# A change to a kernel

A Trainium2 kernel in Tile. Each change is traced through the code before it is run; then its result is given, and at the end why.

## The inputs

From the reference program:

~~~python
D_MODEL = 1024
BATCH = 1
SEQ = 512
DEPTH = 1
DEC_BATCH = 8
DEC_SEQ = 4
PAST_LEN = 256
PAGE_SIZE = 128
D_CONV = 512
CONV_WIDTH = 3
N_HEADS = 8
HEAD_DIM = 64
D_ATTN = N_HEADS * HEAD_DIM
Q_BLOCK = 128
N_GROUPS = 4
EXPERTS_PER_GROUP = 4
N_EXPERTS = N_GROUPS * EXPERTS_PER_GROUP
TOP_K = 2
D_EXPERT = 512
LN_EPS = 1e-5
DEEPNORM_ALPHA = (2 * DEPTH) ** 0.25
DEEPNORM_BETA = (8 * DEPTH) ** -0.25
N_IN = 3 * D_CONV + 3 * D_ATTN + N_HEADS + 2 * D_MODEL
SPLIT_POINTS = (D_CONV, 2 * D_CONV, 3 * D_CONV,
                3 * D_CONV + D_ATTN, 3 * D_CONV + 2 * D_ATTN, 3 * D_CONV + 3 * D_ATTN,
                3 * D_CONV + 3 * D_ATTN + N_HEADS, 3 * D_CONV + 3 * D_ATTN + N_HEADS + D_MODEL)
kernel_name = 'hybrid_conv_fox_hmoe_decode_step'
_drawn_inputs = setup_inputs
def setup_inputs(seed: int = 0) -> dict:
    key = jax.random.key(seed)
    ks = jax.random.split(key, 24)
    n_pages = PAST_LEN // PAGE_SIZE
    n_used = DEC_BATCH * n_pages
    n_pool = n_used + (n_used + 3) // 4
    f32 = jnp.float32
    nrm = lambda k, shape, s: jax.random.normal(k, shape, f32) * s
    page_table = jax.random.permutation(ks[0], n_pool)[:n_used].reshape(DEC_BATCH, n_pages).astype(jnp.int32)
    return {
        'x_prompt': nrm(ks[1], (BATCH, SEQ, D_MODEL), 1.0),
        'x_sample': nrm(ks[2], (DEC_BATCH, DEC_SEQ, D_MODEL), 1.0),
        'cache_k': nrm(ks[3], (DEPTH, n_pool, PAGE_SIZE, N_HEADS, HEAD_DIM), 1.0),
        'cache_v': nrm(ks[4], (DEPTH, n_pool, PAGE_SIZE, N_HEADS, HEAD_DIM), 1.0),
        'cache_logf': jax.nn.log_sigmoid(3.0 + nrm(ks[5], (DEPTH, n_pool, PAGE_SIZE, N_HEADS), 1.0)),
        'state_conv': nrm(ks[6], (DEPTH, DEC_BATCH, CONV_WIDTH - 1, D_CONV), 0.5),
        'page_table': page_table,
        'w_in': nrm(ks[7], (DEPTH, D_MODEL, N_IN), D_MODEL ** -0.5),
        'b_f': 3.0 + nrm(ks[8], (DEPTH, N_HEADS), 0.5),
        'conv_w': nrm(ks[9], (DEPTH, CONV_WIDTH, D_CONV), 0.5),
        'w_conv_out': nrm(ks[10], (DEPTH, D_CONV, D_MODEL), D_CONV ** -0.5),
        'w_attn_out': nrm(ks[11], (DEPTH, D_ATTN, D_MODEL), D_ATTN ** -0.5),
        'w_o': nrm(ks[12], (DEPTH, D_MODEL, D_MODEL), DEEPNORM_BETA * D_MODEL ** -0.5),
        'ln1_g': 1.0 + nrm(ks[13], (DEPTH, D_MODEL), 0.05),
        'ln1_b': nrm(ks[14], (DEPTH, D_MODEL), 0.02),
        'w_group': nrm(ks[15], (DEPTH, D_MODEL, N_GROUPS), D_MODEL ** -0.5),
        'w_router': nrm(ks[16], (DEPTH, D_MODEL, N_EXPERTS), D_MODEL ** -0.5),
        'w1': nrm(ks[17], (DEPTH, N_EXPERTS, D_MODEL, D_EXPERT), D_MODEL ** -0.5),
        'w3': nrm(ks[18], (DEPTH, N_EXPERTS, D_MODEL, D_EXPERT), D_MODEL ** -0.5),
        'w2': nrm(ks[19], (DEPTH, N_EXPERTS, D_EXPERT, D_MODEL), DEEPNORM_BETA * D_EXPERT ** -0.5),
        'ln2_g': 1.0 + nrm(ks[20], (DEPTH, D_MODEL), 0.05),
        'ln2_b': nrm(ks[21], (DEPTH, D_MODEL), 0.02),
    }
def setup_inputs(seed=0):
    import zlib
    import numpy as np
    out = dict(_drawn_inputs(seed))
    spreads = {}
    factors = {'cache_logf': 4.753, 'ln2_b': 2.755}
    for name, (base, spread) in spreads.items():
        noise = np.random.default_rng([zlib.crc32(name.encode()), seed]).standard_normal(out[name].shape)
        drawn = base * np.exp(spread * noise) if base else spread * noise
        out[name] = __import__('jax').numpy.asarray(drawn.astype(out[name].dtype))
    for name, factor in factors.items():
        out[name] = (out[name] * factor).astype(out[name].dtype)
    return out
~~~

## The kernel

This version passes the check below. Parts that the changes do not touch are left out, as marked.

~~~python
from contextlib import ExitStack
import concourse.bass as bass
import concourse.tile as tile
from concourse import mybir
from concourse._compat import with_exitstack
from concourse.masks import make_identity
import concourse._compat as _compat
def _quiet(msg, *args, **kwargs):
    kwargs.pop("level", None)
_compat.warn_once_per_call_stack = _quiet
_compat.log.warn_once_per_call_stack = _quiet
F32 = mybir.dt.float32
F32R = mybir.dt.float32r
BF = mybir.dt.bfloat16
F16 = mybir.dt.float16
I32 = mybir.dt.int32
AF = mybir.ActivationFunctionType
ALU = mybir.AluOpType
AX = mybir.AxisListType.X
PSUM = bass.MemoryType.PSUM
D = 1024
NPR = 512
NSM = 32
T = NPR + NSM
HT = T // 2
NT = 5
NH = 8
HD = 64
PG = 128
NE = 16
NG = 4
EG = 4
NR = NG + NE
DE = 512
EPS = 1e-5
ALPHA = 2.0 ** 0.25
CAP = 96
BIG = 1.0e30
FAR = 1024.0
NRB = 2
NPRE = 6
UN0 = 2
SB = 3
NE0 = 2
TAIL = """add01 mean0- square0- add11 mean1- square1- add20 add21 mean2- square2- inverse0- factor0p norm_pool0-
# ... lines 46 to 48 left out
WB = 4
KC = 2
ORDER = (4, 0, 1, 2, 3)
RING = ["pre"] * NPRE + ["rawb"] * NRB + ["raw"] * 2 + ["half"] * 6
LAG = 2
MID = 4
FIRST = (1, 2, 3, 0, 4)
WARM = 8
HOLDO = 1
WS = 1
XF = 3
QK0 = 5
QK1 = 4
WX = 1
WU = 1
XW = 3
CW = 3
X1Q = "gggaa"
ACQ = "gggaa"
AQ0 = 3
PE0 = 2
P0 = 1000
PM = 2
ZPE = (3, 4)
AHEAD = 5
THR0 = 16
YB = 2
NXG = 3
VW = 260
LATE = (15, 16, 17)
ACTU = (13, 14)
C_XC, C_BG, C_CG, C_Q, C_K, C_V, C_FG, C_GA, C_GB = 0, 512, 1024, 1536, 2048, 2560, 3072, 3080, 4104
@with_exitstack
def layer_kernel(ctx: ExitStack, tc: tile.TileContext, i_, o_):
# ... lines 83 to 88 left out
    cf_rows = i_["cache_logf"].rearrange("l n p h -> (l n) (p h)")
    n_rows = ck_rows.shape[0]
    n_pool = cf_rows.shape[0]
    st_rows = i_["state_conv"].rearrange("l n r c -> (l n r) c")
    ptab = i_["page_table"]
# ... lines 94 to 112 left out
    def rows_of(t):
        return 128 if t < 4 else NSM
    x1d = tc.dram_tile([T, D], F32, name="x1d")
    acc = tc.dram_tile([T, D], F32, name="acc")
    cdr = tc.dram_tile([NH, NPR], F32, name="cdr")
    const = ctx.enter_context(tc.tile_pool(name="const", bufs=1))
    base_p = ctx.enter_context(tc.tile_pool(name="basep", bufs=1))
    psum = ctx.enter_context(tc.tile_pool(name="psum", bufs=1, space=PSUM))
    ph1 = ExitStack()
    p1 = ph1.enter_context(tc.tile_pool(name="p1", bufs=1))
    pha = ExitStack()
    pa = pha.enter_context(tc.tile_pool(name="pa", bufs=1, side="right"))
    def half(name, shape, dt=F32):
        return base_p.tile(shape, dt, name=name, tag="half", bufs=6)
    def halves_of(name, shape, dt=F32):
        return [half(f"{name}{a}", shape, dt) for a in range(2)]
    def ps_mm(name):
        return psum.tile([128, 2, 512], F32, name=name, tag="mm", bufs=2)
    def ps_s(name):
        return psum.tile([128, 512], F32, name=name, tag="s", bufs=2)
    def ps_t(name):
        return psum.tile([128, 4, 128], F32, name=name, tag="t", bufs=1)
    def ps_o(name):
        return psum.tile([128, 4, 128], F32, name=name, tag="o", bufs=1)
    def split(src, shape, name, eng=None):
        h = base_p.tile(shape, F32R, name=name + "h", tag="wh", bufs=WB)
        l = base_p.tile(shape, F32R, name=name + "l", tag="wl", bufs=WB)
        nc.scalar.activation(h, src, AF.Copy)
        (eng or nc.vector).tensor_sub(l, src, h.bitcast(F32))
        return h, l
    def mm3(out, ah, al, bh, bl, first, last):
        mm(out, al, bh, start=first, stop=False)
        mm(out, ah, bl, start=False, stop=False)
        return mm(out, ah, bh, start=False, stop=last)
    onesb = const.tile([128, 128], BF, name="onesb")
    nc.vector.memset(onesb, 1.0)
    wake = ps_s("wake")
    for a in range(WARM):
        mm(wake, onesb, onesb.unsqueeze(1).to_broadcast([128, 4, 128]), start=True, stop=True)
    ident = const.tile([128, 128], F32, name="ident")
    make_identity(nc, ident)
    def f8(name, dt=F32, shape=None):
        return p1.tile(shape or [128, 4, T], dt, name=name, tag="f8", bufs=5)
    def raw_tile(name, w=256):
        return base_p.tile([128, 8, w], F32, name=name, tag="raw", bufs=2)
    def raw_in(c0, name, w=256):
        r = raw_tile(name, w)
        raw_ins.append(nc.sync.dma_start(r, w_in[:, :, c0:c0 + w]))
        return r
    raw_ins = []
    xa = [f8(f"xa{a}", shape=[128, 2, D]) for a in range(3)]
    def x_in(t):
        n = rows_of(t)
        nc.sync.dma_start(xa[t // 2][:n, t % 2], x_p[t * 128:(t + 1) * 128, :] if t < 4 else x_s)
    x_in(0)
    rv = [raw_tile("wv0", VW)]
    for a in range(2):
        nc.sync.dma_start(rv[0][:, 4 * a:4 * a + 4], w_in[:, 4 * a:4 * a + 4, C_V:C_V + VW])
    x_in(1)
    x_in(2)
    x_in(3)
    x_in(4)
    rv.append(raw_in(C_V + VW, "wv1", VW))
    bfb = pa.tile([128, NH], F32, name="bfb")
    nc.gpsimd.dma_start(bfb, i_["b_f"].to_broadcast([128, NH]))
    cw = p1.tile([128, 3, 4], F32, name="cw")
    nc.gpsimd.dma_start(cw, i_["conv_w"].rearrange("l j (f p) -> p (l j) f", p=128),
                        allow_slow_non_contiguous=True)
    st_sb = p1.tile([16, 512], F32, name="st_sb", tag="stsb")
    nc.gpsimd.dma_start(st_sb, st_rows)
    ptb = pa.tile([128, 16], I32, name="ptb")
    nc.gpsimd.dma_start(ptb, ptab.rearrange("n j -> (n j)").unsqueeze(0).to_broadcast([128, 16]))
    pt16 = pa.tile([16, 1], I32, name="pt16")
    for j in range(2):
        nc.gpsimd.dma_start(pt16[8 * j:8 * j + 8, :], ptab[:, j:j + 1])
    wrr = const.tile([128, 8, NR], F32, name="wrr")
    nc.gpsimd.dma_start(wrr[:, :, :NG], w_g)
    nc.gpsimd.dma_start(wrr[:, :, NG:], w_r)
    gb = const.tile([128, 2, 8], F32, name="gb")
# ... lines 192 to 196 left out
    def x_feat(t):
        n = rows_of(t)
        cs = slice(t * 128, t * 128 + n)
        pm = [ps_t("xT"), ps_o("xT")]
        for k in range(8):
            nc.tensor.transpose(pm[k // 4][:, k % 4, :n], xa[t // 2][:n, t % 2, k * 128:(k + 1) * 128], ident[:n, :n])
        done = [nc.scalar.activation(xth[a][:, :, cs], pm[a][:, :, :n], AF.Copy) for a in range(2)]
        done += [nc.vector.tensor_sub(xtl[a][:, :, cs], pm[a][:, :, :n], xth[a][:, :, cs].bitcast(F32))
                 for a in range(2)]
        if t == NT - 1:
            for a in range(2):
                nc.vector.tensor_copy(smp[:, 4 * a:4 * a + 4], pm[a][:, :, :n])
        return done
    smp = pa.tile([128, 8, NSM], F32, name="smp")
    sel = const.tile([128, NSM], F32, name="sel")
    halves = [(0, slice(0, HT)), (1, slice(HT, T))]
    def sample_rows(name, smp, w_of, n, part):
        pm = ps_mm(name)
        for i in range(2):
            for c in range(4):
                k = 2 * c + i
                mm(pm[32 * c:32 * c + 32, 0, :n], smp[:, k], w_of(k), start=i == 0, stop=i == 1,
                   skip_group_check=True)
        nc.scalar.activation(part[:, :n], pm[:, 0, :n], AF.Copy)
        mm(pm[:NSM, 1, :n], sel, part[:, :n], start=True, stop=True)
        return pm[:NSM, 1, :n]
    v = pa.tile([128, NT, 512], F32, name="v")
    zf = pa.tile([128, NT, NH], F32, name="zf")
    nc.gpsimd.memset(zf[:, 4], 0.0)
    xs = [x_feat(0)]
    x0 = xs[0]
    nc.vector.tensor_reduce(sel, ident.rearrange("p (c j) -> p j c", c=4), axis=AX, op=ALU.add)
    for un in range(2):
        hl = []
        for a in (0, 3, 6):
            with ExitStack() as st:
                if un or a:
                    for i in x0[1::2]:
                        st.enter_context(tc.issue_after(i.ins))
                hl.append(split(rv[un][:, a:min(a + 3, 8)], [128, min(3, 8 - a), VW], "wv"))
        def w_of(k):
            return hl[k // 3][0][:, k % 3], hl[k // 3][1][:, k % 3]
        for t in (range(NT) if un == 0 else (4, 0, 1, 2, 3)):
            n = rows_of(t)
            if un == 0 and t + 1 < NT and t:
                xs.append(x_feat(t + 1))
                x0 = xs[min(t + 1, XW)]
            if t < 4:
                pm = ps_mm("pv")
                ts = slice(t * 128, t * 128 + n)
                for k in range(8):
                    if (un, t, k) == (0, 0, XF):
                        xs.append(x_feat(1))
                        x0 = xs[min(1, XW)]
                    mm3(pm[:n, 0, :VW], xth[k // 4][:, k % 4, ts], xtl[k // 4][:, k % 4, ts], *w_of(k), k == 0, k == 7)
                pv = pm[:n, 0, :VW]
            else:
                part = pa.tile([128, VW], F32, name="vpart", tag="at_t", bufs=2)
                pv = sample_rows("pvs", smp, lambda k: rv[un][:, k], VW, part)
            if un == 0:
                nc.scalar.activation(v[:n, t, :VW], pv, AF.Copy)
            else:
                nc.scalar.activation(v[:n, t, VW:], pv[:, :512 - VW], AF.Copy)
                nc.vector.tensor_add(zf[:n, t], pv[:, 512 - VW:], bfb[:n])
    nc.gpsimd.dma_start(vp_o.rearrange("(t p) c -> p t c", p=128), v[:, :4])
    nc.gpsimd.dma_start(vs_o, v[:NSM, 4])
    zz = zf.rearrange("p t h -> p (t h)")
    lft = pa.tile([128, NT, NH], F32, name="lft")
    def fs(name):
        return pa.tile([128, NT * NH], F32, name=name)
    az, ez, u, lu = fs("az"), fs("ez"), fs("uz"), fs("lu")
    nc.scalar.activation(az, zz, AF.Abs)
    nc.scalar.activation(ez, az, AF.Exp, scale=-1.0)
    nc.vector.tensor_scalar(u, ez, 1.0, None, op0=ALU.add)
    ln_done = nc.scalar.activation(lu, u, AF.Ln)
    wtab = const.tile([128, 1], F32, name="wtab")
    if WX:
        with tc.issue_after(ln_done.ins):
            nc.scalar.activation(wtab, az[:, 0:1], AF.Exp, scale=0.0)
    nc.vector.tensor_scalar(lu, lu, 1e-30, None, op0=ALU.add)
    nc.vector.tensor_scalar(u, u, 1.0, 1e-30, op0=ALU.subtract, op1=ALU.add)
    nc.vector.reciprocal(u, u)
    nc.vector.tensor_mul(lu, lu, u)
    nc.vector.tensor_mul(lu, lu, ez)
    nc.vector.scalar_tensor_tensor(lft.rearrange("p t h -> p (t h)"), zz, 0.0, lu, op0=ALU.min, op1=ALU.subtract)
    nc.gpsimd.dma_start(fp_o.rearrange("(t p) h -> p t h", p=128), lft[:, :4])
    nc.gpsimd.dma_start(fs_o, lft[:NSM, 4])
    held = ExitStack()
    held.enter_context(tc.issue_after(xs[CW][-1].ins))
    identb = const.tile([128, 128], BF, name="identb")
    nc.vector.tensor_copy(identb, ident)
    ones = pa.tile([128, 288], F32, name="ones")
    nc.gpsimd.memset(ones, 1.0)
    upto = pa.tile([128, 128], F32, name="upto")
    nc.gpsimd.affine_select(upto, ones[:, :128], pattern=[[1, 128]], compare_op=ALU.is_ge, fill=0.0,
                            base=0, channel_multiplier=-1)
    upto4 = pa.tile([NSM, NSM], F32, name="upto4")
    nc.gpsimd.affine_select(upto4.rearrange("p (n q) -> p n q", q=4),
                            upto[:NSM, :NSM].rearrange("p (n q) -> p n q", q=4), pattern=[[-4, 8], [0, 4]],
                            compare_op=ALU.is_ge, fill=0.0, base=0, channel_multiplier=1)
    cmask = pa.tile([128, 128], BF, name="cmask")
# ... lines 298 to 300 left out
    later = pa.tile([128, 128], F32, name="later")
    nc.gpsimd.affine_select(later, ones[:, :128], pattern=[[-1, 128]], compare_op=ALU.is_gt, fill=0.0,
                            base=0, channel_multiplier=1)
    before = const.tile([128, 128], BF, name="before")
    nc.gpsimd.affine_select(before, ones[:, :128], pattern=[[1, 128]], compare_op=ALU.is_gt, fill=0.0,
                            base=0, channel_multiplier=-1)
    rsel = pa.tile([NH, 4, NH, 4], F32, name="rsel")
# ... lines 308 to 310 left out
    prow = const.tile([128, 1], I32, name="prow")
    nc.gpsimd.iota(prow, pattern=[[0, 1]], base=0, channel_multiplier=1)
    pcol = const.tile([128, 1], F32, name="pcol")
    nc.vector.tensor_copy(pcol, prow)
    slot = const.tile([128, CAP], BF, name="slot")
    nc.gpsimd.iota(slot, pattern=[[1, CAP]], base=1, channel_multiplier=0,
                   allow_small_or_imprecise_dtypes=True)
    rn = pa.tile([128, 2], F32, name="rn")
    rni = pa.tile([128, 2], I32, name="rni")
# ... lines 320 to 322 left out
    coln = p1.tile([128, 2, 8, 4], F32, name="coln", tag="trc", bufs=2)
# ... lines 324 to 327 left out
    smask = pa.tile([128, 2, 32], BF, name="smask")
    for g in range(2):
        a = p1.tile([128, 32], F32, name="sma", tag="tra", bufs=2)
        b = p1.tile([128, 32], F32, name="smb", tag="trb", bufs=2)
        nc.vector.tensor_scalar(a, coln[:, 0].rearrange("p a b -> p (a b)"), -4.0 * g, rn[:, 0:1],
                                op0=ALU.add, op1=ALU.is_equal)
        nc.vector.tensor_scalar(b, coln[:, 1].rearrange("p a b -> p (a b)"), rn[:, 1:2], None,
                                op0=ALU.is_le)
        nc.vector.tensor_mul(a, a, b)
        nc.vector.tensor_scalar(smask[:, g], a, 1.0, BIG, op0=ALU.subtract, op1=ALU.mult)
    pgi = pa.tile([128, 16], I32, name="pgi")
# ... lines 339 to 341 left out
    def page(rows, x, slot_):
        nc.gpsimd.indirect_dma_start(out=pages[slot_ // 4][:, slot_ % 4], out_offset=None, in_=rows,
                                     in_offset=bass.IndirectOffsetOnAxis(ap=pgi[:, x:x + 1], axis=0))
    for x in range(8):
        page(ck_rows, x, x)
    def proj_steps(wh, wl, box, name="pj"):
        pm = ps_mm(name)
        for hf, cs in halves:
            for k in range(8):
                mm3(pm[:, hf, :HT], wh[:, k], wl[:, k], xth[k // 4][:, k % 4, cs], xtl[k // 4][:, k % 4, cs], k == 0, k == 7)
                if k == 3:
                    yield
            if hf == 0:
                yield
        box.append(pm[:, :, :HT])
    def proj(wh, wl):
        box = []
        for _ in proj_steps(wh, wl, box):
            pass
        return box[0]
    def h2(ap):
        return ap.rearrange("p (a b) -> p a b", a=2)
    def cols(raw, c, name):
        return split(raw[:, :, c * 128:(c + 1) * 128], [128, 8, 128], name)
    qT, kT = f8("qT"), f8("kT")
    def qk_steps(un):
        raws = [raw_in(c0 + 256 * un, "wqk") for c0 in (C_Q, C_K)]
        for c in range(2):
            for dst, raw, sc in ((qT, raws[0], HD ** -0.5), (kT, raws[1], 1.0)):
                box = []
                yield from proj_steps(*cols(raw, c, "wqk"), box)
                nc.scalar.activation(h2(dst[:, 2 * un + c]), box[0], AF.Copy, scale=sc)
                yield
    stT = p1.tile([128, 4, 16], F32, name="stT")
    ych, ycl = f8("ych", F32R), f8("ycl", F32R)
    ctl = p1.tile([128, 4, 2 + 16], F32, name="ctl")
    def conv_steps():
        for un in range(2):
            rc = raw_in(C_CG + 256 * un, "wcg")
            rx = raw_in(C_XC + 256 * un, "wxc")
            rb = None
            vs = []
            for c in range(2):
                f = 2 * un + c
                box = []
                yield from proj_steps(*cols(rc, c, "wcg"), box)
                cg = p1.tile([128, T], F32, name="cg", tag="tra", bufs=2)
                nc.scalar.activation(h2(cg), box[0], AF.Copy)
                yield
                box = []
                yield from proj_steps(*cols(rx, c, "wxc"), box)
                pm = box[0]
                U = p1.tile([128, 2 + NPR + 48], F32, name="U", tag="trb", bufs=2)
# ... lines 395 to 401 left out
                V = p1.tile([128, T], F32, name="V", tag="trc", bufs=2)
                Vs = V[:, NPR:].rearrange("p (n q) -> p n q", q=4)
                nc.vector.tensor_scalar(V[:, :NPR], U[:, 0:NPR], cw[:, 0, f:f + 1], None, op0=ALU.mult)
                nc.vector.tensor_scalar(Vs, Us[:, :, 0:4], cw[:, 0, f:f + 1], None, op0=ALU.mult)
                for j in (1, 2):
                    nc.vector.scalar_tensor_tensor(V[:, :NPR], U[:, j:j + NPR], cw[:, j, f:f + 1], V[:, :NPR],
# ... lines 408 to 411 left out
                nc.vector.tensor_copy(ctl[:, f, 2:].rearrange("p (n r) -> p n r", r=2), Us[:, :, 4:6])
                vs.append(V)
                yield
            rb = raw_in(C_BG + 256 * un, "wbg")
            for c in range(2):
                f = 2 * un + c
                box = []
                yield from proj_steps(*cols(rb, c, "wbg"), box)
                V = vs[c]
                nc.vector.tensor_mul(h2(V), h2(V), box[0])
                nc.scalar.activation(ych[:, f], V, AF.Copy)
                nc.vector.tensor_sub(ycl[:, f], V, ych[:, f].bitcast(F32))
                yield
    def run(gen, n=10 ** 9):
        for _ in range(n):
            if next(gen, run) is run:
                return
# ... lines 429 to 437 left out
    cq = pa.tile([128, 4, NH], F32, name="cq")
    nc.vector.tensor_copy(cq.rearrange("p t h -> p (t h)"), cpv[:, :32])
    esb = pa.tile([NH, NSM], F32, name="esb")
# ... lines 441 to 444 left out
    nege = pa.tile([NH, NSM], F32, name="nege")
    nc.vector.tensor_scalar(nege, esb, -1.0, None, op0=ALU.mult)
    run(first_qk, QK1)
    sps = ps_o("sps")
    for f in range(4):
        nc.tensor.transpose(sps[:, f, :16], st_sb[:, f * 128:(f + 1) * 128], ident[:16, :16])
    nc.vector.tensor_copy(stT, sps[:, :, :16])
    cqT = ps_t("cqT")
    for t in range(4):
        nc.tensor.transpose(cqT[:NH, t], cq[:, t], ident)
    cc = p1.tile([NH, NPR], F32, name="cc", tag="stsb")
    nc.vector.tensor_copy(cc, cqT[:NH].rearrange("p a b -> p (a b)"))
    nc.gpsimd.dma_start(cdr, cc)
    run(first_qk)
    def later_steps():
        yield from qk_steps(1)
        yield from conv_steps()
    rest = later_steps()
    OT = f8("OT")
    ckbs = {}
    qks = {}
    def scores(pr, i):
        if i == 0:
            ckbs[pr] = pa.tile([128, 2, NPR], F32, name="ckb", tag="ckb", bufs=2)
            for hh in range(2):
                nc.gpsimd.dma_start(ckbs[pr][:, hh], cdr[2 * pr + hh:2 * pr + hh + 1, :].to_broadcast([128, NPR]))
        if i == 1:
            h_ = base_p.tile([128, 2, NPR], F32R, name="qkh", tag="wh", bufs=WB)
            l_ = base_p.tile([128, 2, NPR], F32R, name="qkl", tag="wl", bufs=WB)
            for a, src in enumerate((qT, kT)):
                nc.scalar.activation(h_[:, a], src[:, pr, :NPR], AF.Copy)
                nc.vector.tensor_sub(l_[:, a], src[:, pr, :NPR], h_[:, a].bitcast(F32))
            qks[pr] = (h_, l_)
        n = 128 * (i + 1)
        nm = pa.tile([128, 3, 2], F32, name="nm", tag="nm", bufs=4)
        out = []
        for hh in range(2):
            rs = slice(64 * hh, 64 * hh + 64)
            S = ps_s("S")
            if i == 0:
                mm(S[:, :n], qT[rs, pr, :n], kT[rs, pr, :n], start=True, stop=False, skip_group_check=True)
            else:
                h_, l_ = qks[pr]
                a, b = (slice(i * 128, n), slice(0, n))
# ... lines 489 to 493 left out
            tt = pa.tile([128, 512], F32, name="at_t", tag="at_t", bufs=2)
            nc.vector.scalar_tensor_tensor(tt[:, :n], S[:, :n], cq[:, i, h:h + 1], ckbs[pr][:, hh, :n],
                                           op0=ALU.add, op1=ALU.subtract)
            nc.vector.tensor_reduce(nm[:, 0, hh:hh + 1], tt[:, :n], axis=AX, op=ALU.max, negate=True)
            pp = pa.tile([128, 512], F32, name="at_p", tag="at_p", bufs=4)
            nc.scalar.activation(pp[:, :n], tt[:, :n], AF.Exp, bias=nm[:, 0, hh:hh + 1],
                                 accum_out=nm[:, 1, hh:hh + 1])
            out.append(pp)
        nc.vector.reciprocal(nm[:, 2], nm[:, 1])
        for hh in range(2):
            nc.vector.tensor_scalar(out[hh][:, :n], out[hh][:, :n], nm[:, 2, hh:hh + 1], None, op0=ALU.mult)
        return out
    def weights_t(i, pp):
        ptp = ps_mm("ptp")
        for hh in range(2):
            for j in range(i + 1):
                nc.tensor.transpose(ptp[:, hh, j * 128:(j + 1) * 128], pp[hh][:, j * 128:(j + 1) * 128], ident)
        pt = pa.tile([128, 2, 512], F32, name="at_pt", tag="at_pt", bufs=2)
        n = 128 * (i + 1)
        nc.scalar.activation(pt[:, :, :n], ptp[:, :, :n], AF.Copy)
        return pt
    def values(pr, i, pt):
        po = (ps_t if i % 2 else ps_o)("po")[:, 0]
        for j in range(i + 1):
            for hh in range(2):
                h = 2 * pr + hh
                mm(po[64 * hh:64 * hh + 64], v[:, j, h * HD:(h + 1) * HD], pt[:, hh, j * 128:(j + 1) * 128],
                   start=j == 0, stop=j == i, skip_group_check=True)
        nc.scalar.activation(OT[:, pr, i * 128:(i + 1) * 128], po, AF.Copy)
    jobs = [(pr, i) for pr in range(4) for i in range(4)]
    pp = scores(*jobs[0])
    for x, (pr, i) in enumerate(jobs):
        if x == 13:
            lg = pa.tile([16, PG, NH], F32, name="lg", tag="ckb", bufs=2)
            nc.gpsimd.indirect_dma_start(out=lg.rearrange("p a b -> p (a b)"), out_offset=None, in_=cf_rows,
                                         in_offset=bass.IndirectOffsetOnAxis(ap=pt16[:, 0:1], axis=0))
        run(rest, 1)
        nxt = scores(*jobs[x + 1]) if x + 1 < len(jobs) else None
        pt = weights_t(i, pp)
        run(rest, 1)
# ... lines 534 to 537 left out
    for h in range(NH):
        nc.tensor.transpose(lpv[:, h], lg[:, :, h], ident[:16, :16])
    lt = pa.tile([128, 16, NH], F32, name="lt", tag="lt")
    nc.vector.tensor_copy(lt.rearrange("p x h -> p h x"), lpv)
# ... lines 542 to 547 left out
    dd = pa.tile([128, 2, 64], F32, name="dd", tag="dd")
    nc.vector.tensor_copy(dd, dps[:, 0].rearrange("p (a b) -> p a b", a=2))
    for g in range(2):
        tg = NPR + 16 * g
        qbd = pa.tile([128, 4, 4, 32], F32, name="qbd", tag="at_t", bufs=2)
# ... lines 553 to 559 left out
        eqr = pa.tile([NH, 4, NH, 4], F32, name="eqr", tag="eqr")
# ... lines 561 to 564 left out
        dde = pa.tile([128, 2, 32, 4], F32, name="dde", tag="dde")
# ... lines 566 to 568 left out
        S = ps_s("Ss")
# ... lines 570 to 574 left out
        for j in range(2):
            mm(S[:, j * 128:(j + 1) * 128], dde[:, j].rearrange("p a b -> p (a b)"), ident, start=j == 0, stop=False,
               skip_group_check=True)
        for x in range(8):
            n, j = x // 2, x % 2
            kps = (ps_t if x % 2 else ps_o)("kps")
            for pr in range(4):
                nc.tensor.transpose(kps[:, pr], pages[x // 4][:, x % 4, pr * 128:(pr + 1) * 128], ident)
            page(cv_rows, 8 * g + x, x)
            kt = pa.tile([128, 4, 128], F32, name="kt", tag="at_pt", bufs=2)
            nc.scalar.activation(kt, kps, AF.Copy)
            run(rest, 1)
            for pr in range(4):
# ... lines 588 to 590 left out
        nm = pa.tile([128, 3], F32, name="nms", tag="nm", bufs=4)
        nc.vector.tensor_reduce(nm[:, 0:1], S[:, :288], axis=AX, op=ALU.max, negate=True)
        pp = pa.tile([128, 288], F32, name="sp", tag="at_t", bufs=2)
        nc.scalar.activation(pp, S[:, :288], AF.Exp, bias=nm[:, 0:1], accum_out=nm[:, 1:2])
        nc.vector.reciprocal(nm[:, 2:3], nm[:, 1:2])
        if WS and g == 1:
            nc.scalar.activation(wtab, nm[:, 1:2], AF.Sigmoid, scale=0.0)
        run(rest, 2)
        ptp = ps_t("sptp")
        for j in range(2):
            nc.tensor.transpose(ptp[:, j], pp[:, j * 128:(j + 1) * 128], ident)
        nc.tensor.transpose(ptp[:NSM, 2], pp[:, 256:288], ident)
        pt = pa.tile([128, 3, 128], F32, name="spt", tag="at_pt", bufs=2)
        nc.vector.tensor_copy(pt[:, :2], ptp[:, :2])
# ... lines 605 to 615 left out
        so = pa.tile([128, 512], F32, name="so", tag="at_p", bufs=4)
        nc.vector.tensor_scalar(so, po, nm[:, 2:3], None, op0=ALU.mult)
        run(rest, 1)
        sot = ps_t("sot")
        for pr in range(4):
            nc.tensor.transpose(sot[:, pr], so[:, pr * 128:(pr + 1) * 128], ident)
        sov = sot.rearrange("p a (n h q) -> p a n h q", n=4, h=NH)
        ov = OT[:, :, tg:tg + 16].rearrange("p a (n q) -> p a n q", q=4)
# ... lines 624 to 629 left out
    for t in range(NT):
# ... lines 631 to 634 left out
        ko = pa.tile([128, 4, 128], F32, name="ko", tag="at_pt", bufs=2)
# ... lines 636 to 643 left out
    cpo = p1.tile([2, 512], F32, name="cpo", tag="tra", bufs=2)
# ... lines 645 to 649 left out
    cso = p1.tile([16, 512], F32, name="cso", tag="tra", bufs=2)
    cso_last = nc.vector.tensor_copy(cso, cps[:16].rearrange("p a b -> p (a b)"))
    nc.gpsimd.dma_start(cs_o, cso)
    def raw_4k(src, name, tag="raw"):
        r = base_p.tile([128, 4, 512], F32, name=name, tag=tag, bufs=2)
        nc.sync.dma_start(r, src)
        return r
    pha.close()
    pr_p = ctx.enter_context(tc.tile_pool(name="prp", bufs=1, side="right"))
    loads = []
    ring = {"n": 0, "p": 0, "e": []}
    ring_order = RING
    def raw_e(src, name):
        if ring["e"]:
            return ring["e"].pop(0)
        return raw_load(src, name)
    def raw_load(src, name):
# ... lines 667 to 670 left out
        elif kind == "pre":
            r = pr_p.tile([128, 4, 512], F32, name=name, tag="pre", bufs=NPRE)
        elif kind == "raw":
            r = base_p.tile([128, 4, 512], F32, name=name, tag="raw", bufs=2)
        else:
            r = p2.tile([128, 4, 512], F32, name=name, tag="rawb", bufs=NRB)
# ... lines 677 to 688 left out
        if ring["n"] > THR0:
            tc.add_manual_dep(ld.ins, loads[-1 - AHEAD].ins.name,
# ... lines 691 to 695 left out
    def branch(w_out, c_gate, sh, sl, first):
        late = []
        def output(f, e, wh, wl, c):
            m = mix[f // 4][:, f % 4]
            py = ps_mm("py")
            for hf, cs in halves:
                for k in range(4):
                    mm3(py[:, hf, :HT], wh[:, k, c * 128:(c + 1) * 128], wl[:, k, c * 128:(c + 1) * 128],
                        sh[:, k, cs], sl[:, k, cs], k == 0, k == 3)
            if first:
                nc.vector.tensor_mul(h2(m), h2(e), py[:, :, :HT])
            else:
                nc.vector.tensor_mul(h2(e), h2(e), py[:, :, :HT])
                nc.vector.tensor_add(m, m, e)
        for un in range(4):
# ... lines 711 to 716 left out
            for c in range(2):
# ... lines 718 to 720 left out
                e = p1.tile([128, T], F32, name="sg", tag=("tra", "trb", "trc")[f % 3], bufs=2)
# ... lines 722 to 748 left out
    p2 = ctx.enter_context(tc.tile_pool(name="p2", bufs=1))
    msm = p2.tile([128, 8, NSM], F32, name="msm", tag="soh", bufs=2)
# ... lines 751 to 754 left out
    for b in range(NXG):
        xgs.append(p2.tile([128, D], F32, name=f"xg{b}"))
# ... lines 757 to 762 left out
    def lnw(i, w):
        for a, nm_ in enumerate((f"ln{i}_g", f"ln{i}_b")):
            nc.sync.dma_start(w[a], i_[nm_].to_broadcast([128, D]))
        return w
    wr3 = p2.tile([128, 2, 8, 32], F32, name="wr3", tag="xgh", bufs=1)
# ... lines 768 to 772 left out
    def small(name, shape, dt=F32):
        return p2.tile([128] + shape, dt, name=name)
    def bc(ap, k):
        return ap.unsqueeze(len(ap.shape)).to_broadcast(list(ap.shape) + [k])
# ... lines 777 to 788 left out
    stt = p2.tile([128, NT, 2, 6], F32, name="stt")
    mvs = p2.tile([128, NT, 5], F32, name="mvs")
    def ln_stats(z, n, t, a):
        nc.vector.bn_stats(stt[:n, t, a], z[:n, a * 512:(a + 1) * 512])
    def ln_scale(n, t):
        m = mvs[:n, t]
        nc.vector.bn_aggr(m[:, 0:2], stt[:n, t])
        i = nc.vector.tensor_scalar(m[:, 2:3], m[:, 1:2], EPS, None, op0=ALU.add)
        nc.scalar.activation(m[:, 2:3], m[:, 2:3], AF.Sqrt)
        nc.vector.reciprocal(m[:, 3:4], m[:, 2:3])
        return m, i
    warm = p2.tile([128, 1], F32, name="warm")
    nc.vector.memset(warm, 1.0)
    def warm_sqrt():
        nc.scalar.activation(warm, warm, AF.Sqrt)
# ... lines 804 to 808 left out
    lpart = p2.tile([128, NT, 128], F32, name="lpart", tag="xgl", bufs=1)
# ... lines 810 to 813 left out
    def parts_of(x, n, cm=None):
# ... lines 815 to 819 left out
        zT = p2.tile([128, 4, 128], F32, name="zT", tag=("hh", "hl")[x % 2], bufs=1)
# ... lines 821 to 833 left out
        dv = p2.tile([128, 5, 4, 4], F32, name="dv", tag="dv", bufs=2)
# ... lines 835 to 848 left out
    def ln1_out(x):
# ... lines 850 to 852 left out
        x1 = p2.tile([128, D], F32, name="x1", tag="y", bufs=YB)
# ... lines 854 to 879 left out
    for n in range(2):
        cs = slice(n * 512, (n + 1) * 512)
        hl = []
# ... lines 883 to 886 left out
        for x in (FIRST if n == 0 else range(NT)):
            t = order[x]
            if (n, x) == (0, 3):
                ones2 = p2.tile([128, 128], F32, name="ones2", tag="soh", bufs=2)
                nc.gpsimd.memset(ones2, 1.0)
                wsum = p2.tile([128, 2, 32], F32, name="wsum", tag="dv", bufs=2)
# ... lines 893 to 906 left out
            else:
                part = p2.tile([128, 512], F32, name="opart", tag="su", bufs=1)
# ... lines 909 to 911 left out
            if n == 1:
                sc, agg_last = ln_scale(m, t)
                cm = p2.tile([128, NR], F32, name="cm", tag="cm", bufs=2)
# ... lines 915 to 921 left out
                def both(x=x, cm=cm):
                    parts_of(x, 1, cm)
                    if x < NT - 1:
                        ln1_out(x)
# ... lines 926 to 937 left out
    def onehots(e):
        oh = p2.tile([128, NT, CAP], BF, name="soh", tag="soh", bufs=2)
        nc.vector.tensor_tensor(oh, slot.unsqueeze(1).to_broadcast([128, NT, CAP]), bc(pos[:, :, e], CAP),
                                op=ALU.is_equal)
        onehot[e] = oh
        return oh
    def to_index(e, me):
        return nc.vector.tensor_scalar(gix[:CAP, e:e + 1], me, FAR, None, op0=ALU.add)
    def place(e):
        pmt = ps_s("pmt")
        oh = onehots(e)
        for x in range(NT):
            mm(pmt[:CAP, :5], oh[:, x], mv[:, x, e], start=x == 0, stop=x == NT - 1)
        me = p2.tile([CAP, 1], F32, name="me", tag="me", bufs=2)
        nc.vector.tensor_reduce(me, pmt[:CAP, 0:2], axis=AX, op=ALU.add)
        to_index(e, me)
        nc.vector.tensor_reduce(gat[:CAP, e:e + 1], pmt[:CAP, 2:5], axis=AX, op=ALU.add)
    def gather(e):
        return nc.gpsimd.indirect_dma_start(out=xgs[e % NXG][:CAP], out_offset=None, in_=x1d,
                                     in_offset=bass.IndirectOffsetOnAxis(ap=gix[:CAP, e:e + 1], axis=0),
                                     bounds_check=T - 1, oob_is_err=False)
    def place_early(e):
        oh = onehots(e)
        pm0 = ps_s("pm0")
        for x in range(NT):
            mm(pm0[:CAP, :1], oh[:, x], tokh[:, x:x + 1], start=x == 0, stop=x == NT - 1)
        return to_index(e, pm0[:CAP, :1]), gather(e)
    def gates_early(e):
        oh = onehot[e]
        pg0 = ps_s("pg0")
        for x in range(NT):
            mm(pg0[:CAP, :3], oh[:, x], mv[:, x, e, 2:5], start=x == 0, stop=x == NT - 1)
        nc.vector.tensor_reduce(gat[:CAP, e:e + 1], pg0[:CAP, :3], axis=AX, op=ALU.add)
# ... lines 971 to 981 left out
    pick = p2.tile([128, NT, NE], F32, name="pick", tag="dv", bufs=2)
    m1, m2, gm = small("m1", [NT]), small("m2", [NT]), small("gm", [NT])
    nc.vector.tensor_mul(pick, oh1, el)
    nc.vector.tensor_reduce(m1, pick, axis=AX, op=ALU.add)
    nc.vector.tensor_mul(pick, oh2, el)
    nc.vector.tensor_reduce(m2, pick, axis=AX, op=ALU.add)
    ge = small("ge", [NT, 4])
    nc.vector.tensor_mul(ge, goh, gl)
    nc.vector.tensor_reduce(gm, ge, axis=AX, op=ALU.add)
# ... lines 991 to 993 left out
    nc.vector.tensor_reduce(pg, ge, axis=AX, op=ALU.add)
# ... lines 995 to 1008 left out
    gr = p2.tile([128, NT, NE], F32, name="gr", tag="dv", bufs=2)
# ... lines 1010 to 1023 left out
    nc.vector.tensor_reduce(pmax, pos.rearrange(flat), axis=AX, op=ALU.max)
# ... lines 1025 to 1030 left out
    def pieces(raw, name):
        out = []
        for b in range(2):
            ring["p"] += 1
            pool = ring["p"] <= PE0 or (ring["p"] > P0 and ring["p"] % PM == 0)
            with ExitStack() as st:
                if not pool and ring["p"] <= 8:
                    st.enter_context(tc.issue_after(gix0.ins))
                out.append(split(raw[:, 2 * b:2 * b + 2], [128, 2, 512], name, nc.gpsimd if pool else None))
        return out
    def x_t(e):
        xh = p2.tile([128, 8, CAP], F32R, name="xgh", tag="xgh", bufs=1)
        xl = p2.tile([128, 8, CAP], F32R, name="xgl", tag="xgl", bufs=1)
        for q in range(2):
            pp = (ps_t if q == 0 else ps_o)("xgT")
            for k in range(4):
                nc.tensor.transpose(pp[:, k, :CAP], xgs[e % NXG].rearrange("c (p k) -> c k p", k=8)[:CAP, 4 * q + k],
                                    ident[:CAP, :CAP])
            sl = slice(4 * q, 4 * q + 4)
            nc.scalar.activation(xh[:, sl], pp[:, :, :CAP], AF.Copy)
            nc.vector.tensor_sub(xl[:, sl], pp[:, :, :CAP], xh[:, sl].bitcast(F32))
        return xh, xl
    def up(e, i, pab, xh, xl):
        for a in range(2):
            raw = raw_e((w1, w3)[i][:, e, 4 * a:4 * a + 4], "we")
            hl = pieces(raw, "we")
            for kk in range(4):
                k = 4 * a + kk
                wh, wl = hl[kk // 2]
                mm3(pab[:CAP, i], xh[:, k], xl[:, k], wh[:, kk % 2], wl[:, kk % 2], k == 0, k == 7)
    def glu(pab):
        su = p2.tile([CAP, 512], F32, name="su", tag="su", bufs=1)
        nc.scalar.activation(su, pab[:CAP, 0], AF.Silu)
        nc.vector.tensor_mul(su, su, pab[:CAP, 1])
        return su
    def h_t(su, tag=None):
# ... lines 1067 to 1069 left out
        if tag:
            both = p2.tile([128, 8, CAP], F32R, name="hhl", tag=tag, bufs=1)
            hh, hl_ = both[:, :4], both[:, 4:]
        else:
            hh = p2.tile([128, 4, CAP], F32R, name="hh", tag="hh", bufs=1)
            hl_ = p2.tile([128, 4, CAP], F32R, name="hl", tag="hl", bufs=1)
# ... lines 1076 to 1080 left out
    def down_pieces(e, n):
        return pieces(raw_e(w2[:, e, :, n * 512:(n + 1) * 512], "wd"), "wd")
    def down_mm(py, hl, hh, hl_, ks=range(4)):
        for k in ks:
            wh, wl = hl[k // 2]
            pe_last.append(mm3(py[:CAP], hh[:, k], hl_[:, k], wh[:, k % 2], wl[:, k % 2], k == 0, k == 3))
    def down_half(e, n, hh, hl_):
        hl = down_pieces(e, n)
        py = ps_s("py")
        down_mm(py, hl, hh, hl_)
        return py[:CAP]
    def down(e, hh, hl_):
        y = p2.tile([CAP, D], F32, name="y", tag="y", bufs=YB)
        for n in range(2):
            py = down_half(e, n, hh, hl_)
            nc.scalar.activation(y[:, n * 512:(n + 1) * 512], py, AF.Copy, scale=gat[:CAP, e:e + 1])
        nc.gpsimd.indirect_dma_start(out=acc, out_offset=bass.IndirectOffsetOnAxis(ap=gix[:CAP, e:e + 1], axis=0),
                                     in_=y, in_offset=None, bounds_check=T - 1, oob_is_err=False,
                                     compute_op=ALU.add)
    E0 = NE - KC
    yhl, ohT = {}, {}
    def onehots_t(e):
        if not ohT:
            ohT["all"] = pr_p.tile([CAP, KC, NT, 128], F32R, name="ohT", tag="pre", bufs=NPRE)
        ohp = psum.tile([CAP, NT, 128], BF, name="ohp", tag="o", bufs=1)
        for x in range(NT):
            nc.tensor.transpose(ohp[:, x], onehot[e][:, x], identb)
        ohT[e] = ohT["all"][:, e - E0]
        nc.vector.tensor_copy(ohT[e], ohp)
    def keep_half(e, n, py):
        cs = slice(n * 512, (n + 1) * 512)
        yh, yl = yhl[e][:, 0, cs], yhl[e][:, 1, cs]
        return (nc.scalar.activation(yh, py, AF.Copy, scale=gat[:CAP, e:e + 1]),
                nc.vector.scalar_tensor_tensor(yl, py, gat[:CAP, e:e + 1], yh.bitcast(F32), op0=ALU.mult,
                                               op1=ALU.subtract))
    def down_kept(e, hh, hl_):
        yhl[e] = p2.tile([CAP, 2, D], F32R, name="yhl", tag="rawb", bufs=NRB)
        for n in range(2):
            keep_half(e, n, down_half(e, n, hh, hl_))
# ... lines 1120 to 1157 left out
    def z_load(x):
        t = order[x]
        if x % 2 == 0:
            zt.append(pr_p.tile([128, 2, D], F32, name="z", tag="pre", bufs=NPRE))
        m = rows_of(t)
        z = zt[-1][:m, x % 2]
        nc.sync.dma_start(z, acc[t * 128:t * 128 + m, :])
    def z_part(x, e, ns=(0, 1)):
        m = rows_of(order[x])
        for n in ns:
            cs = slice(n * 512, (n + 1) * 512)
            mm(pz[x][n][:m], ohT[e][:, x, :m], yhl[e][:, 1, cs], start=e == E0, stop=False)
            pe_last.append(mm(pz[x][n][:m], ohT[e][:, x, :m], yhl[e][:, 0, cs], start=False,
                              stop=e == NE - 1 and x not in ZPE))
    pz = {}
    def z_bank(x):
        if x == 2:
            pz[x] = [(ps_t, ps_o)[n]("pz2").rearrange("p a b -> p (a b)") for n in range(2)]
        elif x == SB:
            pz[x] = [ps_s("pz3") for n in range(2)]
        else:
            p = ps_mm("pz")
            pz[x] = [p[:, n] for n in range(2)]
        for e in range(E0, NE - 1):
            z_part(x, e)
# ... lines 1183 to 1186 left out
    lw = pr_p.tile([128, 2, D], F32, name="lnw", tag="pre", bufs=NPRE)
    ln_g, ln_b = lnw(2, [lw[:, a] for a in range(2)])
    nc.scalar.activation(warm[:CAP], su[:, 0:1], AF.Sqrt, scale=0.0)
    junk = p2.tile([128, D], F32, name="junk", tag="y", bufs=YB)
    ws = [p2.tile([128, 8], F32, name=f"ws{t}") for t in range(NT)]
    eps2 = p2.tile([128, 1], F32, name="eps2")
    nc.gpsimd.memset(eps2, EPS / ALPHA ** 2)
    class Rows:
        def __init__(self, t, z, keep=lambda i: i):
            m = rows_of(t)
            self.t, self.m, self.z, self.keep = t, m, z[:m], keep
            self.s, self.nm, self.q, self.r, self.v, self.f, self.s2, self.nf = (ws[t][:m, a:a + 1] for a in range(8))
        def half(self, n):
            return self.z[:, n * 512:(n + 1) * 512]
        def add(self, n, pz):
            self.keep(nc.vector.scalar_tensor_tensor(self.half(n), self.half(n), 1.0, pz[n][:self.m], op0=ALU.mult,
                                                     op1=ALU.add, accum_out=(self.s, self.s2)[n]))
        def copy(self, n, pz):
            self.keep(nc.scalar.activation(self.half(n), pz[n][:self.m], AF.Copy, accum_out=(self.s, self.s2)[n]))
        def mean(self):
            self.keep(nc.vector.tensor_scalar(self.nm, self.s, self.s2, -1.0 / D, op0=ALU.add, op1=ALU.mult))
        def square(self):
            self.keep(nc.scalar.activation(junk[:self.m], self.z, AF.Square, bias=self.nm, accum_out=self.q))
            self.keep(nc.scalar.activation(self.r, self.q, AF.Sqrt, bias=eps2[:self.m], scale=1.0 / D))
        def inverse(self):
            self.keep(nc.vector.reciprocal(self.r, self.r))
        def factor(self, eng):
            k = self.keep
            k(eng.tensor_scalar(self.v, self.q, 1.0 / D, EPS / ALPHA ** 2, op0=ALU.mult, op1=ALU.add))
            if eng is nc.vector:
                self.inverse()
            if eng is nc.vector:
                k(eng.scalar_tensor_tensor(self.f, self.v, self.r, self.r, op0=ALU.mult, op1=ALU.mult))
            else:
                k(eng.tensor_mul(self.f, self.v, self.r))
                k(eng.tensor_mul(self.f, self.f, self.r))
            k(eng.tensor_scalar(self.f, self.f, -0.5, 1.5, op0=ALU.mult, op1=ALU.add))
            k(eng.tensor_mul(self.f, self.f, self.r))
        def gain(self):
            self.keep(nc.vector.scalar_tensor_tensor(self.z, self.z, self.nm, ln_g[:self.m], op0=ALU.add,
                                                     op1=ALU.mult))
        def offset(self):
            self.keep(nc.vector.scalar_tensor_tensor(self.z, self.z, self.f, ln_b[:self.m], op0=ALU.mult,
                                                     op1=ALU.add))
        def offset_half(self, n):
            self.keep(nc.vector.scalar_tensor_tensor(self.half(n), self.half(n), self.f,
                                                     ln_b[:self.m, n * 512:(n + 1) * 512], op0=ALU.mult, op1=ALU.add))
            dst = y_p[self.t * 128:(self.t + 1) * 128, n * 512:(n + 1) * 512]
            self.keep((nc.sync, nc.scalar)[n].dma_start(dst, self.half(n)))
        def scale(self):
            self.keep(nc.scalar.activation(self.z, self.z, AF.Copy, scale=self.f))
        def offset_pool(self):
            self.keep(nc.gpsimd.tensor_add(self.z, self.z, ln_b[:self.m]))
        def norm_pool(self):
            self.keep(nc.gpsimd.tensor_mul(self.nf, self.nm, self.f))
            self.keep(nc.gpsimd.tensor_scalar(self.z, self.z, self.f, self.nf, op0=ALU.mult, op1=ALU.add))
        def gain_pool(self):
            self.keep(nc.gpsimd.tensor_mul(self.z, self.z, ln_g[:self.m]))
        def out(self, eng=nc.sync):
            self.keep(eng.dma_start(y_p[self.t * 128:(self.t + 1) * 128, :] if self.t < 4 else y_s, self.z))
    rows = [Rows(t, zt[x // 2][:, x % 2], tc.keep_in_program_order) for x, t in enumerate(order)]
    e = NE - 1
    yhl[e] = p2.tile([CAP, 2, D], F32R, name="yhl", tag="rawb", bufs=NRB)
    py = ps_s("py")
    down_mm(py, down_pieces(e, 0), *ht2)
    keep_half(e, 0, py[:CAP])
    py = ps_s("py")
# ... lines 1254 to 1256 left out
        hl = down_pieces(e, 1)
# ... lines 1258 to 1289 left out
    with tc.If(top > CAP):
        for e in range(E0, NE):
            yo = p2.tile([CAP, D], F32, name="yo", tag="xgl", bufs=1)
# ... lines 1293 to 1303 left out
        with tc.For_i(0, NE, 1) as e:
            gov = p2.tile([128, NT], F32, name="gov")
# ... lines 1306 to 1313 left out
            for n in range(2):
                wt = base_p.tile([128, 1, 4, 512], F32, name="wt2", tag="raw", bufs=2)
                nc.sync.dma_start(wt, w2[:, bass.ds(e, 1), :, n * 512:(n + 1) * 512])
                wdn.append(wt)
            for t in range(NT):
                m = rows_of(t)
                xt = p2.tile([128, D], F32, name="xt", tag="xgl", bufs=1)
                nc.sync.dma_start(xt[:m], x1d[t * 128:t * 128 + m, :])
                xT = p2.tile([128, 8, 128], F32, name="xoT", tag="xgh", bufs=1)
# ... lines 1323 to 1332 left out
                su = p2.tile([128, 512], F32, name="suo", tag="su", bufs=1)
# ... lines 1334 to 1338 left out
                hT = p2.tile([128, 4, 128], F32, name="hoT", tag="hh", bufs=1)
# ... lines 1340 to 1357 left out
_INS = ['x_prompt', 'x_sample', 'cache_k', 'cache_v', 'cache_logf', 'state_conv', 'page_table',
        'w_in', 'b_f', 'conv_w', 'w_conv_out', 'w_attn_out', 'w_o', 'ln1_g', 'ln1_b',
        'w_group', 'w_router', 'w1', 'w3', 'w2', 'ln2_g', 'ln2_b']
_OUTS = [((1, 512, 1024), 'float32'), ((8, 4, 1024), 'float32'),
# ... lines 1362 to 1364 left out
def kernel(**inputs):
# ... lines 1366 to 1372 left out
    for name in _INS:
        a = _np.ascontiguousarray(inputs[name])
        arrays[f"in_{name}_dram"] = a
        ins[name] = nc.dram_tensor(f"in_{name}_dram", a.shape, _mybir.dt.from_np(a.dtype), kind="ExternalInput").ap()
    for i, (shape, dtype) in enumerate(_OUTS):
        dt = _mybir.dt.from_np(_np.dtype(dtype))
        outs.append(nc.dram_tensor(f"out_{i}_dram", shape, dt, kind="ExternalOutput").ap())
# ... lines 1380 to 1384 left out
~~~

## The check

Each version is built for the chip and then run in the instruction-level simulator with its race detector on. The run must end, and the outputs must be finite and agree with the reference within bounds. A version can fail by a data race, a semaphore race, a deadlock, NaN or inf, wrong values, a read of memory that it has not written, or a refusal by the build. The simulator fills memory that was never written with NaN and refuses most reads of bytes that still belong to an earlier tile. Tile gives a tile its slot at its first write; tiles of one tag take their slots in the order in which the code first writes them, while other ready work may be reordered; a deadlock over slots is found when the kernel is built.

## Change 1, to the kernel above

~~~diff
--- before.py
+++ after.py
@@ -57,6 +57,7 @@
 HOLDO = 1
 WS = 1
 XF = 3
+RV = (0,)
 QK0 = 5
 QK1 = 4
 WX = 1
@@ -134,10 +135,13 @@
         return psum.tile([128, 4, 128], F32, name=name, tag="t", bufs=1)
     def ps_o(name):
         return psum.tile([128, 4, 128], F32, name=name, tag="o", bufs=1)
-    def split(src, shape, name, eng=None):
+    def split(src, shape, name, eng=None, rnd=None):
         h = base_p.tile(shape, F32R, name=name + "h", tag="wh", bufs=WB)
         l = base_p.tile(shape, F32R, name=name + "l", tag="wl", bufs=WB)
-        nc.scalar.activation(h, src, AF.Copy)
+        if rnd:
+            rnd.tensor_copy(h, src)
+        else:
+            nc.scalar.activation(h, src, AF.Copy)
         (eng or nc.vector).tensor_sub(l, src, h.bitcast(F32))
         return h, l
     def mm3(out, ah, al, bh, bl, first, last):
@@ -225,7 +229,6 @@
     nc.gpsimd.memset(zf[:, 4], 0.0)
     xs = [x_feat(0)]
     x0 = xs[0]
-    nc.vector.tensor_reduce(sel, ident.rearrange("p (c j) -> p j c", c=4), axis=AX, op=ALU.add)
     for un in range(2):
         hl = []
         for a in (0, 3, 6):
@@ -233,11 +236,14 @@
                 if un or a:
                     for i in x0[1::2]:
                         st.enter_context(tc.issue_after(i.ins))
-                hl.append(split(rv[un][:, a:min(a + 3, 8)], [128, min(3, 8 - a), VW], "wv"))
+                hl.append(split(rv[un][:, a:min(a + 3, 8)], [128, min(3, 8 - a), VW], "wv",
+                                rnd=nc.vector if un == 0 and a in RV else None))
         def w_of(k):
             return hl[k // 3][0][:, k % 3], hl[k // 3][1][:, k % 3]
         for t in (range(NT) if un == 0 else (4, 0, 1, 2, 3)):
             n = rows_of(t)
+            if (un, t) == (0, 1):
+                nc.vector.tensor_reduce(sel, ident.rearrange("p (c j) -> p j c", c=4), axis=AX, op=ALU.add)
             if un == 0 and t + 1 < NT and t:
                 xs.append(x_feat(t + 1))
                 x0 = xs[min(t + 1, XW)]
~~~

### Trace

1. The diff, hunk by hunk.
   - Constant `RV = (0,)`: new name, read in the `split` call of the v projection.
   - `split` gains `rnd=None`; with `rnd` set, `rnd.tensor_copy(h, src)` replaces `nc.scalar.activation(h, src, AF.Copy)`. Touches tags "wh" and "wl" (4 slots each).
   - The `tensor_reduce` into `sel` leaves its place before `for un in range(2)`.
   - The call passes `rnd=nc.vector if un == 0 and a in RV else None`.
   - The `tensor_reduce` into `sel` reappears at `(un, t) == (0, 1)`.

2. Which calls change engine? The loop is `for a in (0, 3, 6)`. For un=0: a=0 is in RV, so VectorE; a=3 and a=6 give None, so ScalarE. For un=1 the first operand of the `and` is false, so all three stay on ScalarE. The other callers, `cols` and `pieces` among them, pass at most `eng`; `pieces` passes it as the fourth positional argument, which is still `eng`, and `rnd` comes after it. One instruction changes engine.

3. Operands of the new copy: `h` is [128, 3, 260] F32R in SBUF, `src` is `rv[0][:, 0:3]` of a [128, 8, 260] F32 tile, so [128, 3, 260]. Shapes match. Both start at partition 0. The copy is 780 elements, one source, both in SBUF, outermost free dimension 3 on both sides, odd and equal, so the conditions for the two-port mode may hold. Source and destination are different tiles (tags "raw" and "wh"), so the Trainium skill's warning about overlapping operands in that mode does not bite.

4. Does a VectorE write to an F32R tile round as a matmul operand needs? The printed code already writes F32R from VectorE: `nc.vector.tensor_sub(xtl[a][:, :, cs], ...)`, `nc.vector.tensor_sub(ycl[:, f], ...)` and `nc.vector.tensor_copy(ohT[e], ohp)`. The last is a `tensor_copy` with an F32R output that feeds `mm(pz[x][n][:m], ohT[e][:, x, :m], ...)`. The dtype is legal as this instruction's output, and the matmul accepts its result. That case carries only 0 and 1, so it shows nothing about rounding of general values.

5. What if the copy rounded differently from the activation, or not at all? The next line is `(eng or nc.vector).tensor_sub(l, src, h.bitcast(F32))`, and it reads what `h` really holds. If the copy rounds, `l` is the exact remainder up to its own rounding, and `mm3` sums al·bh + ah·bl + ah·bh. A different tie rule moves the last kept bit of `h` and `l` compensates. If the copy wrote full fp32, `l` would be 0 and precision would rest on the matmul's treatment of `h`. VectorE computes in fp32 and converts on write, and the existing subtractions into F32R rely on that same output conversion. The low parts in the passing code would lose little if unconverted, so they do not prove it alone, but the output conversion belongs to the output dtype. Even in the worse case the loss would cover k=0..2 of v's first 260 columns at about the reduced-format step. No wrong value follows from a printed line.

6. Read-after-write between neighbours: on VectorE the copy writes `h`, and the subtraction then reads `h` on the same engine. The Trainium skill's VectorE page warns that the drain does not make such a pair safe without a semaphore. Here the access history records `h` as written and then read through `h.bitcast(F32)`, a view of the same tile, so the dependency is tracked and the semaphores are generated. The same shape of pair stands in `nc.vector.reciprocal(u, u)` followed by `tensor_mul(lu, lu, u)`. The hazard closes.

7. Input quadrants: the subtraction reads `src` and `h`, both SBUF tensors at partition 0. It is therefore not the kind of two-input instruction that can hang. The copy has one input.

8. Slots of "wh"/"wl" for the first trips. un=0 takes slots 1, 2, 3 for a=0, 3, 6. un=1: a=0 takes slot 4, a=3 needs slot 1 released, a=6 needs slot 2. The first write of `h` is now on VectorE for slot 1 only, and later ones are on ScalarE. Slot 1 is free at the start, so the copy waits for no release, only for the DMA into `rv[0][:, 0:4]`. First-write order of the tag still follows code order.

9. Can that copy block the queue in a cycle? VectorE is in order, so instructions behind the copy wait for the first wv0 DMA. That DMA waits on nothing computed: `raw` has 2 slots and wv0 is the first. Ahead of it in code are the subtractions of `x_feat(0)`, which need xa0, itself loaded on `nc.sync` before. The old subtraction already waited on the same DMA through the ScalarE copy. No cycle.

10. `issue_after`: for un=0, a=0 the condition `un or a` is false, so the block is empty and the copy gets no extra edge. For a=3, x0[1::2] of the list [act0, act1, sub0, sub1] gives act1 and sub1; each edge applies to instructions on that one's engine. The new copy is not among them. For un=1, x0 is `xs[min(t + 1, XW)]`, already traced. Unchanged.

11. The moved reduction: who reads `sel`? `sample_rows` does first, through `mm(pm[:NSM, 1, :n], sel, part[:, :n], ...)`. For un=0 t runs 0, 1, 2, 3, 4, and `sample_rows` is called in the else branch at t=4. The write is traced at t=1, three trips earlier. For un=1 the order starts at t=4, after all of un=0. Each later reader comes after the write in program order.

12. Is anything between the old and new places a reader? The `split` calls, `x_feat(1)` at (0, 0, 3), and `mm3` for t=0 do not touch `sel`. The condition `(un, t) == (0, 1)` holds exactly once, so `sel` is written once; a tile of `const` with bufs=1 has no rival under its own name.

13. Does the reduction still read intact data? `ident` is a `const` tile made by `make_identity` before, and it is only read after. The view is `p (c j) -> p j c` with c=4, j=32, output [128, 32], the same operands as before. No `with` block encloses the new place: the `ExitStack` of the split loop has closed, so no edge is added. VectorE's place for it shifts behind the un=0 subtractions, and those wait on DMAs and on `x_feat(0)` only, never on `sel`.

14. PSUM: `x_feat(1)` at k=3 uses tags "t" and "o" with bufs=1, released by the activations and subtractions of `x_feat(0)`. Those precede the new copy in code; even if reordered, the copy needs no PSUM, so "t" and "o" cannot be held by it. Tag "mm" for `pv` is likewise untouched.

15. Space: no tile is added and no shape grows. The other users of "wh" keep their sizes.

16. Weighing: every index, slot and reader closes. The riskiest new access is the VectorE `tensor_copy(h, src)` into F32R; it closes on the `tensor_sub` that reads back `h.bitcast(F32)` and on the existing `nc.vector.tensor_copy(ohT[e], ohp)`. The moved `sel` write closes on t=1 preceding t=4. The left-out lines are not needed for either. The forecast is a pass, with small doubt left on the rounding of the copy.

Verdict before the run: it passes the check (chance of passing: 94 in 100).

### Result

The version passed the check.

## Why change 1 passed

A near version read memory that it had not written, or went out of bounds:

~~~text
RuntimeError: Attempt to read data for sbuf tensor sel_126 (id: 25) accessed memory that's uninitialized
~~~

From that version to this one:

~~~diff
--- before.py
+++ after.py
@@ -57,5 +57,5 @@
 HOLDO = 1
 WS = 1
-XF = 0
+XF = 3
 RV = (0,)
 QK0 = 5
@@ -243,4 +243,6 @@
         for t in (range(NT) if un == 0 else (4, 0, 1, 2, 3)):
             n = rows_of(t)
+            if (un, t) == (0, 1):
+                nc.vector.tensor_reduce(sel, ident.rearrange("p (c j) -> p j c", c=4), axis=AX, op=ALU.add)
             if un == 0 and t + 1 < NT and t:
                 xs.append(x_feat(t + 1))
@@ -290,5 +292,4 @@
     identb = const.tile([128, 128], BF, name="identb")
     nc.vector.tensor_copy(identb, ident)
-    nc.vector.tensor_reduce(sel, ident.rearrange("p (c j) -> p j c", c=4), axis=AX, op=ALU.add)
     ones = pa.tile([128, 288], F32, name="ones")
     nc.gpsimd.memset(ones, 1.0)
~~~

The easiest place to break was the moved write of `sel`. In the un=0 pass t runs 0 to 4, and `if (un, t) == (0, 1):` traces the `tensor_reduce` three trips before that first reader. In the un=1 pass the reader at t=4 comes first, but the write is already behind it.

The near version traced the reduction after `nc.vector.tensor_copy(identb, ident)`, behind both passes. The call of `sample_rows` in each of the two passes then reads `sel` with no earlier writer. The near version also had `XF = 0`, which only moves where `x_feat(1)` is traced and does not touch `sel`. Its message names `sel_126` as uninitialized, the same tile.

The deciding rule comes from the code and the message: Tile builds a read's dependency on writes traced before it, so a writer traced later cannot feed it.

The other new access, `rnd.tensor_copy(h, src)`, runs for un=0, a=0 only. The next line, `tensor_sub(l, src, h.bitcast(F32))`, reads the same tile, so the pair is tracked and `l` takes up whatever rounding `h` received. That is how a different rounding stays harmless. The passing run covers the simulator; the chip was not run.

The trace in hindsight. The forecast was right. Step 11 decided it: the write at t=1 precedes the reader at t=4 in un=0, and un=1 starts at t=4 only afterwards.

Step 13 is false where it says the un=0 subtractions "wait on DMAs and on `x_feat(0)` only". For a=3 and a=6 they also wait for `nc.scalar.activation(h, src, AF.Copy)`, and for a=0 for the new VectorE copy. None of these waits on `sel`, so the conclusion stands.

Step 5 left the rounding of the copy open. The run settles that the outputs stay within the check's bounds in the simulator; it does not show which rounding the copy uses.

To carry over. When the write of a constant tile is moved into or past a loop, find the first trip that reads the tile, including reads inside helper functions, and check that the write is traced before that trip.
